# A change to a kernel

A Trainium2 kernel in raw Bass. Each change is traced through the code before it is run; then its result is given, and at the end why.

## The inputs

From the reference program:

~~~python
D_MODEL = 1024
BATCH = 1
SEQ = 256
DEPTH = 1
DEC_BATCH = 1
DEC_SEQ = 64
PAST_LEN = 128
CHUNK = 64
GLA_HEADS = 4
GLA_DK = D_MODEL // 2 // GLA_HEADS
GLA_DV = D_MODEL // GLA_HEADS
GLA_RANK = 16
GLA_GATE_NORM = 16.0
GLA_NORM_EPS = 1e-5
RWKV_HEAD = 64
RWKV_DIM = D_MODEL
RWKV_HEADS = RWKV_DIM // RWKV_HEAD
RWKV_W_RANK = 64
RWKV_A_RANK = 64
RWKV_G_RANK = 128
RWKV_GN_EPS = 64e-5
SSM_INNER = 2 * D_MODEL
SSM_HEADDIM = 64
SSM_HEADS = SSM_INNER // SSM_HEADDIM
SSM_GROUPS = 4
SSM_STATE = 128
SSM_CONV = 4
SSM_CONV_DIM = SSM_INNER + 2 * SSM_GROUPS * SSM_STATE
SSM_NORM_EPS = 1e-5
N_EXPERTS = 64
TOP_K = 8
N_EXPERT_GROUPS = 8
TOPK_GROUPS = 4
D_EXPERT = D_MODEL // 4
D_SHARED = D_EXPERT
ROUTED_SCALE = 2.5
MOE_BLOCK = 256
DN_ALPHA = (2.0 * DEPTH) ** 0.25
DN_BETA = (8.0 * DEPTH) ** -0.25
LN_EPS = 1e-5
N_GATE = 3 * D_MODEL
GLA_PROJ = 2 * GLA_HEADS * GLA_DK + 2 * GLA_HEADS * GLA_DV + GLA_RANK
SSM_PROJ = SSM_INNER + SSM_CONV_DIM + SSM_HEADS
~~~

The reference program's inputs, by name, type and shape:

~~~text
x_prompt: float32 [1, 256, 1024]
x_sample: float32 [1, 64, 1024]
state_gla: float32 [1, 1, 4, 128, 256]
state_rwkv: float32 [1, 1, 16, 64, 64]
state_rwkv_shift: float32 [1, 1, 1, 3328]
state_ssm: float32 [1, 1, 32, 64, 128]
state_ssm_conv: float32 [1, 1, 3, 3072]
ln_in_g: float32 [1024]
ln_in_b: float32 [1024]
w_in: float32 [1, 1024, 14640]
gla_wa2: float32 [1, 16, 512]
gla_ba: float32 [1, 512]
gla_norm_g: float32 [1, 256]
gla_wo: float32 [1, 1024, 1024]
rwkv_mu: float32 [1, 3328]
rwkv_w0: float32 [1, 1024]
rwkv_w2: float32 [1, 64, 1024]
rwkv_a0: float32 [1, 1024]
rwkv_a2: float32 [1, 64, 1024]
rwkv_g2: float32 [1, 128, 1024]
rwkv_k_k: float32 [1, 1024]
rwkv_k_a: float32 [1, 1024]
rwkv_r_k: float32 [1, 16, 64]
rwkv_ln_g: float32 [1, 1024]
rwkv_ln_b: float32 [1, 1024]
rwkv_wo: float32 [1, 1024, 1024]
ssm_conv_w: float32 [1, 4, 3072]
ssm_conv_b: float32 [1, 3072]
ssm_dt_bias: float32 [1, 32]
ssm_a_log: float32 [1, 32]
ssm_d: float32 [1, 32]
ssm_norm_g: float32 [1, 2048]
ssm_wo: float32 [1, 2048, 1024]
w_out: float32 [1, 1024, 1024]
ln1_g: float32 [1, 1024]
ln1_b: float32 [1, 1024]
w_router: float32 [1, 1024, 64]
router_bias: float32 [1, 64]
exp_w1: float32 [1, 64, 1024, 256]
exp_w3: float32 [1, 64, 1024, 256]
exp_w2: float32 [1, 64, 256, 1024]
sh_w1: float32 [1, 1024, 256]
sh_w3: float32 [1, 1024, 256]
sh_w2: float32 [1, 256, 1024]
ln2_g: float32 [1, 1024]
ln2_b: float32 [1, 1024]
~~~

## The kernel

This version passes the check below. Parts that the changes do not touch are left out, as marked.

~~~python
import concourse.bass as bass
from concourse import mybir
from contextlib import ExitStack
FP32 = mybir.dt.float32
I32 = mybir.dt.int32
ALU = mybir.AluOpType
ACT = mybir.ActivationFunctionType
AX = mybir.AxisListType
D = 1024
KT = D // 128
NTOK = 320
TT3 = 3
L = 64
NCH = NTOK // L
NPC = NCH - 1
HIST = 3
CW = HIST + L
# ... lines 18 to 20 left out
T_Z = 51
T_GLA = 67
T_GATE = 91
NT = 115
# ... lines 25 to 30 stand in the diff
N_RW = PRE + HEAD_R
N_S0 = N_RW + NCH * FILL
N_SSM = N_S0 + HEAD_S
N_G0 = N_SSM + NCH * FILL_S
N_GLA = N_G0 + HEAD_G
assert N_GLA + NPC * FILL_G == NT and N_S0 >= T_GLA and N_G0 >= T_GATE
V_MU, V_W0, V_A0, V_KK, V_KA, V_RK, V_LNG, V_LNB = 0, 26, 34, 42, 50, 58, 66, 74
V_BA, V_GNG, V_CW, V_CB, V_SNG, V_DSK, V_DTB, V_ALOG, V_TOK8 = 82, 86, 88, 184, 208, 224, 240, 241, 242
NV = 245
C_ID, C_ONE, C_BLK, C_M2, C_ML, C_E, C_RST, C_LH, C_PM, C_SEL, C_TRI, C_IOTA = (
    0, 128, 256, 384, 512, 576, 640, 1152, 1280, 1296, 1328, 1456)
NC = 1456 + NTOK
# ... lines 43 to 45 left out
NE, TOPK, NG, DE = 64, 8, 8, 256
CAP = 64
NP = NE // 2
SENT = NP - 2
NBLK = NTOK // CAP
FETCHED = (6, 11, 16, 21, 26)
SLOTS = NTOK * TOPK
MIX_ORDER = (0, 2, 3, 1)
STEP_ORDER = (0, 2, 1, 3)
MERGE_BANKS = ((0, 1, 2, 2), (3, 5, 4, 4))
def hybrid_layer(nc, io):
    ctx = ExitStack()
    with ctx:
        sems = {}
        def sem(name):
            if name not in sems:
                sems[name] = ctx.enter_context(nc.semaphore(name))
            return sems[name]
# ... lines 64 to 66 left out
        PS = ctx.enter_context(nc.psum_tensor("PS", [128, 8, 512], FP32))
        def sb(name, *shape):
            return ctx.enter_context(nc.sbuf_tensor(name, [128, *shape], FP32))
        CON = sb("constants", NC)
        VEC = sb("feature_vectors", NV)
        HISTS = sb("history", NT, 2, HIST)
        H0 = sb("h0", TT3, D)
        H0T = sb("h0T", KT, NTOK)
        REGION = sb("region", 53100 - (NC + NV + NT * 6 + TT3 * D + KT * NTOK))
# ... lines 76 to 78 left out
        at = [0]
# ... lines 80 to 89 left out
        def shaped(v, *shape):
            names = "abcd"[:len(shape)]
            if len(shape) <= 1:
                return v
            return v.rearrange(f"p ({' '.join(names)}) -> p {' '.join(names)}",
                               **{k: s for k, s in zip(names[1:], shape[1:])})
# ... lines 96 to 114 left out
        WR = take(RING, KT, 128)
        STG = take(RING, NCH, CW)
        OT = take(32, NTOK)
        mixer_base = at[0]
# ... lines 119 to 140 left out
        WSUM = [shaped(v, 4, KT // 2, 128) for v in (spare[:, 0:2048], tail)]
# ... lines 142 to 144 left out
        KH = KT // 2
        def quad_sum(b):
            return shaped(PS[:, b, 0:NTOK // 2], NCH, L // 2)
# ... lines 148 to 151 left out
        def pair_weights(p):
            return (EARLY, WR)[p // 2 % 2], 2 * (p % 2)
        def quad_out(i, j):
            return STG[:, i, :, HIST + 32 * j:HIST + 32 * j + 32]
        at[0] = mixer_base
# ... lines 157 to 160 left out
        T1, AB, LB, DT, AC, SELL = take(L), take(L), take(L), take(L), take(L), take(32)
# ... lines 162 to 165 left out
        assert at[0] <= REGION.shape[1], at[0]
        SUMS4 = [bank(0 if c == NPC else 3, 4, L, n=256) for c in range(NCH)]
        at[0] = mixer_base
        UG, UA, WA2 = take(24, L), take(L), take(512)
        T4, AB4, LB4, CS4, EG, EI, EE, QD, KI, KE, RG4 = (take(4, L) for _ in range(11))
        VT, KET, SCT, SG, O8, SQO, RR = take(4, 128), take(2, 128), take(2, L), take(4, 256), take(8, L), take(8, L), take(8, L)
# ... lines 172 to 177 stand in the diff
        W2 = [[v[:, 4096:6144] for v in pair] for pair in slot]
        ROWS = [shaped(REGION[:, (24576 if k < 3 else 0) + k % 3 * 4096:][:, 0:4096], 4, D) for k in range(6)]
# ... lines 180 to 189 stand in the diff
        assert at[0] <= REGION.shape[1], at[0]
        LN1 = Y
        LN2H = shaped(XE.rearrange("p a b -> p (a b)"), 2, 512)
        at[0] = 36864
        WRT, RB, SCO, CHO, TIE3 = take(KT, NE), take(NE), take(3, NE), take(3, NE), take(3, NE)
        SBI, CTOT = take(3, NE), take(NE)
        TOP, GSC, GM, CNT3 = take(3, NG, 8), take(3, 8), take(3, 8), take(3)
        assert at[0] <= 36864 + 768 + 1024
        HF = HISTS.rearrange("p a b c -> p (a b c)")
        TRK = shaped(HF[:, 0:192], 3, NE)
        HID, HIDT = HF[:, 0:256], shaped(HF[:, 256:512], 2, 128)
        HT = H0T.rearrange("p a b -> p (a b)")
# ... lines 202 to 207 stand in the diff
        IDX = ctx.enter_context(nc.sbuf_tensor("row_index", [128, 2], I32))
        FLAG = ctx.enter_context(nc.sbuf_tensor("overflow", [128, 1], I32))
        SKIP = 4096
        def sum_rows(e, k):
# ... lines 212 to 218 left out
                e.tensor_tensor(ACC[:, t, :], ACC[:, t, :], rw[:, 0], ALU.add)
            else:
                e.tensor_copy(ROWS[k][64:128, 0, 0:512], rw[:, 0, 512:D])
                e.drain()
# ... lines 223 to 229 stand in the diff
            e.wait_ge(sem("flag"), 1)
            return e.value_load(FLAG[0:1, 0:1], min_val=0, max_val=1)
        def rows_in_at(c):
            return c // 2 * 16 + (16 if c % 2 else 48)
        LNB = shaped(REGION[:, lnb_base:lnb_base + 2 * D], 2, D)
        BN = shaped(REGION[:, mixer_base + 2 * D:mixer_base + 2 * D + 36], 3, 2, 6)
        MV = shaped(REGION[:, mixer_base + 2 * D + 36:mixer_base + 2 * D + 42], 3, 2)
        RS = REGION[:, mixer_base + 2 * D + 42:mixer_base + 2 * D + 45]
        GBR = REGION[0:16, mixer_base + 2 * D + 48:mixer_base + 2 * D + 176]
        GB = REGION[:, mixer_base + 2 * D + 176:mixer_base + 2 * D + 192]
# ... lines 240 to 246 left out
        def _(sp):
            x = io['x'].rearrange("t p d -> p t d")
# ... lines 249 to 251 left out
            def weights(m, i, first=False):
                n = m * RING + i
                if not first:
                    sp.wait_ge(sem("tile_done"), n - RING + 1)
                sp.dma_start(WR[:, i, :, :], io['w_in'][n, :, :, :]).then_inc(sem(f"weights_in{i}"), 16)
            for i in range(RING):
                nc.sync.sem_inc(sem(f"weights_in{i}"), 48)
                weights(0, i, first=True)
            sp.dma_start(CON[:, 128:], io['consts'][:, 128:]).then_inc(sem("consts_in_or_rows_kept"), 16)
            sp.dma_start(VEC[:, :], io['vecs']).then_inc(sem("vectors_in"), 16)
            sp.dma_start(HISTS[:, :, :, :], io['hist']).then_inc(sem("vectors_in"), 16)
            def paired(p):
                ring, a = pair_weights(p)
                for k in range(2):
                    n = RING + 2 * p + k
                    if p > 1:
                        sp.wait_ge(sem("tile_done"), n - 2 * RING + 1)
                    landed = f"early_in_or_rows_in{a + k}" if ring is EARLY else f"weights_in{a + k}"
                    sp.dma_start(ring[:, a + k, :, :], io['w_in'][head_row(n), :, :, :]).then_inc(sem(landed), 16)
            for p in range(2):
                paired(p)
            for k in range(2):
                sp.dma_start(LNB[:, k, :], io['lnv'][k:k + 1, :].to_broadcast([128, D])).then_inc(sem("ln_in"), 16)
# ... lines 275 to 277 left out
            sp.dma_start(G2, io['small_w'][:, 2 * D:3 * D]).then_inc(sem("small_w_in"), 16)
            def paired_out(p):
                for n in (RING + 2 * p, RING + 2 * p + 1):
                    i = n % RING
                    if n < T_MISC:
                        sp.wait_ge(sem("tile_mixed"), n + 1)
                        sp.dma_start(ut[head_row(n), :, :, HIST:CW], CV[:, i]).then_inc(sem(f"store_done{i}"), 16)
                    elif n < T_XBC:
                        sp.wait_ge(sem("tile_moved"), n + 3)
                        sp.dma_start(ut[n, :, :, :], STG[:, i, :, :]).then_inc(sem(f"store_done{i}"), 16)
            def stored(e):
                for i in range(RING):
                    sp.wait_ge(sem(f"store_done{i}"), 16 * ((e - 1 - i) // RING + 2))
            def first_rows(a, e, landed):
                sp.dma_start(USS[:, 0, a:e], ut[a:e, :, 0, HIST:CW].rearrange("t p w -> p t w")).then_inc(sem(landed), 16)
# ... lines 293 to 313 left out
            def chunk_rows(c):
# ... lines 315 to 317 left out
                sp.dma_start(USS[:, c % 2], ut[0:26, :, c, HIST:CW].rearrange("t p w -> p t w")).then_inc(sem(f"rw_us{c % 2}"), 16)
# ... lines 319 to 321 left out
            def state_out(s):
                sp.wait_ge(sem("rw_state"), NPC + 1 + s)
                sp.dma_start(io['out_rwkv'][s], SS).then_inc(sem("state_out"), 16)
# ... lines 325 to 329 left out
            for s in range(2):
                sp.dma_start(io['out_shift'][s], SHO[:, s]).then_inc(sem("last_rows_out"), 16)
# ... lines 332 to 340 left out
            sp.dma_start(SS, io['st_rwkv']).then_inc(sem("state_in"), 16)
            fill_weights(NPC, range(RING, FILL))
            def conv_rows(c):
                if c > 0:
                    sp.wait_ge(sem("ss_bcs"), c + 1)
                sp.dma_start(XC, ut[T_XBC:T_XBC + 24, :, c, HIST:CW].rearrange("t p w -> p t w")).then_inc(sem("conv_in"), 16)
            def dt_rows(c):
                sp.wait_ge(sem("rows_free"), c + 1)
                sp.dma_start(UM, ut[T_MISC, :, c, HIST:CW]).then_inc(sem("rows_in"), 16)
# ... lines 350 to 358 left out
            for s in range(2):
                sp.dma_start(io['out_conv'][s], CVO[:, s]).then_inc(sem("last_rows_out"), 16)
# ... lines 361 to 363 left out
            for i in range(RING):
                sp.wait_ge(sem(f"store_done{i}"), 16 * (N_S0 // RING + 1))
            def z_rows(c):
                sp.wait_ge(sem("ss_z_free"), c + 1)
                sp.dma_start(UZ, ut[T_Z:T_Z + 16, :, c, HIST:CW].rearrange("t p w -> p t w")).then_inc(sem("ss_z_in"), 16)
# ... lines 369 to 378 left out
            sp.dma_start(io['out_ssm'][0], SN).then_inc(sem("state_out"), 16)
            sp.wait_ge(sem("state_out"), 48)
            sp.dma_start(SN, io['st_ssm']).then_inc(sem("state_in"), 16)
# ... lines 382 to 384 left out
            sp.dma_start(io['out_ssm'][1], SN).then_inc(sem("state_out"), 16)
            weights((N_GLA - 1) // RING, (N_GLA - 1) % RING)
            sp.wait_ge(sem("phase_over"), ENG * 3)
            sp.dma_start(WA2, io['small_w'][:, 3 * D:3 * D + 512]).then_inc(sem("small_w_in"), 16)
            for i in range(RING):
                sp.wait_ge(sem(f"store_done{i}"), 16 * ((T_GATE - 1 - i) // RING + 2))
            def gla(c):
                sp.wait_ge(sem("rows_free"), c + (NCH + 2))
                sp.dma_start(UA, ut[T_MISC, :, c, HIST:CW]).then_inc(sem("rows_in"), 16)
                sp.wait_ge(sem("gate_silu"), c + NCH)
                sp.dma_start(UG, ut[T_GLA:T_GLA + 24, :, c, HIST:CW].rearrange("t p w -> p t w")).then_inc(sem("rows_in"), 16)
                for f in range(FILL_G if c is not NPC else 0):
                    weights(c * (FILL_G // RING) + (N_GLA + f) // RING, (N_GLA + f) % RING)
            def gla_out(s):
                sp.wait_ge(sem("gl_state"), (NPC if s == 0 else NCH) + 1)
                sp.dma_start(io['out_gla'][s], SG).then_inc(sem("state_out"), 16)
                sp.wait_ge(sem("state_out"), 64 + 16 * (s + 1))
            for c in range(NPC):
                gla(c)
            gla(NPC)
# ... lines 405 to 412 stand in the diff
                mixer_weights(1, q, NT + 1 + k)
            for k in range(2):
                sp.dma_start(LN1[:, k, :], io['lnv'][2 + k:3 + k, :].to_broadcast([128, D])).then_inc(sem("ln_in"), 16)
            gla_out(1)
            sp.wait_ge(sem("phase_over"), ENG * 4)
            for i in range(RING):
                sp.wait_ge(sem(f"store_done{i}"), 16 * ((NT + RING - 1 - i) // RING + 1))
# ... lines 420 to 445 stand in the diff
            sp.dma_start(slot[1][1], io['moe_w'][NE, :, :]).then_inc(sem("x_rest_or_shared_in"), 16)
            def up_weights(e, r, i):
                sp.dma_start(W13[r][i], io['moe_w'][e, :, 0:4096]).then_inc(sem(f"weights_in{r}"), 16)
            def down_weights(e, r, i):
                sp.dma_start(W2[r][i], io['moe_w'][e, :, 4096:6144]).then_inc(sem(DOWN_IN[r]), 16)
# ... lines 451 to 470 left out
            for k in range(2):
                sp.dma_start(LN2[:, k, :], io['lnv'][4 + k:5 + k, :].to_broadcast([128, D])).then_inc(sem("ln_in"), 16)
            def rows_in(k):
# ... lines 474 to 478 left out
                sp.dma_start(ROWS[k][0:128 if k < 4 else 64], rows).then_inc(sem(f"early_in_or_rows_in{k}"), 16)
# ... lines 480 to 501 left out
            for k, t in enumerate((1, 0)):
                sp.wait_ge(sem("scaled"), k + 1)
                sp.dma_start(io['out_y'][t], ACC[:, t, :]).then_inc(sem("y_out"), 16)
            sp.wait_ge(sem("scaled"), TT3)
            for h in range(2):
                sp.dma_start(io['out_y'][2, 0:64, 512 * h:512 * h + 512], head(ACC, h)[:, 2, 0:512]).then_inc(sem("y_out"), 16)
            sp.wait_ge(sem("y_out"), 16 * (TT3 + 1))
        @block.tensor
        def _(pe):
            mm, turned = nc.tensor.matmul, nc.tensor.transpose
            def project_part(m, i, ks):
                n = m * RING + i
                if ks[0] == 0:
                    pe.wait_ge(sem(f"weights_in{i}"), (m + 1) * 16)
# ... lines 516 to 518 left out
                if ks[-1] == KT - 1:
                    last.then_inc(sem("tile_done"), 1)
            def project(m, i):
                project_part(m, i, range(KT))
            def project_pair(m, p):
                pair = m * 4 + p
                u = p % 2
                ring, a = pair_weights(p)
                b = a + 1
                X, Z, W = (quad_sum(3 * u + x) for x in range(3))
                def product(out, lhs, rhs, start, freed=False):
                    for k in range(KH):
                        last = mm(out, lhs(k), rhs(k), start=start and k == 0, stop=k == KH - 1, skip_group_check=True)
                        if freed and k < 2:
                            last.then_inc(sem("tile_done"), 1)
                    last.then_inc(sem("quad"), 1)
                for i in (a, b):
                    if p < 2:
                        pe.wait_ge(sem(f"early_in_or_rows_in{i}"), m * 16 + 16)
                    else:
                        pe.wait_ge(sem(f"weights_in{i}"), m * 16 + 80)
                pe.wait_ge(sem("quads_out"), pair + 1)
                product(X, lambda k: ring[:, a, k, :], lambda k: H0H[:, k, 0], True)
                product(Z, lambda k: ring[:, b, KH + k, :], lambda k: TSUM[:, 3, k], True)
                pe.wait_ge(sem("weights_summed"), pair + 1)
                pe.wait_ge(sem("quad_kept"), pair * 4 + 1)
                product(X, lambda k: WSUM[u][:, 1, k], lambda k: TSUM[:, 1, k], False)
                pe.wait_ge(sem("quad_kept"), pair * 4 + 2)
                product(Z, lambda k: ring[:, a, KH + k, :], lambda k: H0H[:, KH + k, 0], True)
                product(W, lambda k: WSUM[u][:, 0, k], lambda k: TSUM[:, 0, k], True, True)
                pe.wait_ge(sem("quad_kept"), pair * 4 + 3)
                product(X, lambda k: WSUM[u][:, 2, k], lambda k: TSUM[:, 2, k], False)
                pe.wait_ge(sem("quad_kept"), pair * 4 + 4)
# ... lines 552 to 575 left out
            for i in range(2):
                first_part(i, slice(128, NTOK)).then_inc(sem("tile_done"), 1)
            for i in range(2, RING):
                project(0, i)
            pe.wait_ge(sem("token_sums"), 1)
# ... lines 581 to 791 left out
            def gla(c):
# ... lines 793 to 809 left out
                if c is NPC:
                    pe.wait_ge(sem("tile_moved"), NT + 2)
# ... lines 812 to 848 left out
                if c is NPC:
                    pe.drain().then_inc(sem("phase_over"), 1)
                    merge_part(1, 0, 3)
                    merge_part(1, 2, 4)
            pe.wait_ge(sem("small_w_in"), 64)
            def merge_part(d, q, b):
                pe.wait_ge(sem(f"weights_in{q}"), d * 16 + 16 * ((NT + RING - 1 - q) // RING + 1))
                for k in range(KT):
                    last = mm(PS[:, b, 0:NTOK], WR[:, q, k, :], OT[:, 8 * q + k, :],
                              start=(k == 0 and q < 3), stop=(k == KT - 1 and q != 2))
                last.then_inc(sem("tile_done"), 1)
            for c in range(NPC):
# ... lines 861 to 883 stand in the diff
                              start=(k == 0), stop=(k == KT - 1))
            last.then_inc(sem("w_out_done"), 1)
            pe.wait_ge(sem("x_last_or_values_or_router_in"), 64)
            def w_out(t, h):
                for k in range(KT):
                    last = mm(PS[:, 2 * t + h, :], MG[:, k, t * 128:t * 128 + 128], WOUT[:, k, h * 512:h * 512 + 512],
# ... lines 890 to 896 left out
            def logits(t):
                pe.wait_ge(sem("h0T_ready"), EVICTED + TT3 - t)
                for k in range(KT):
                    for q in range(2 if t < 2 else 1):
                        o = t * 128 + 64 * q
                        last = mm(head(PS, q)[:, 2 * t, 0:NE], H0T[:, k, o:o + 64], WRT[:, k, :], start=(k == 0), stop=(k == KT - 1))
                last.then_inc(sem("logits"), 1)
            w13 = shaped(W13[1][1], KT, 512)
# ... lines 905 to 910 left out
            w_out(1, 1).then_inc(sem("w_out_done"), 1)
# ... lines 912 to 915 left out
            w_out(0, 1).then_inc(sem("w_out_done"), 1)
# ... lines 917 to 936 left out
            last.then_inc(sem("places"), 1)
# ... lines 938 to 980 left out
            def hidden(n, r, loads):
                pe.wait_ge(sem("x_left"), n + 2)
                pe.wait_ge(sem(f"weights_in{r}"), loads * 32 + 16 * mixer_loads(r))
# ... lines 984 to 1007 left out
            def combine(t, p, first=False, last=False):
                w = 128 if t < 2 else 64
                for h in range(2):
                    out = PS[:, back[t][h], :] if t < 2 else head(PS, h)[:, back[t][h], :]
                    done = mm(out, OH[:, p].rearrange("p a b -> p (a b)")[:, t * 128:t * 128 + w],
# ... lines 1013 to 1020 left out
            def fetched_half(n, h):
                if h == 0:
                    pe.wait_ge(sem("x_left"), n + 1)
                    pe.wait_ge(sem("fetched"), 16 * (FETCHED.index(n) + 1))
# ... lines 1025 to 1075 left out
        def _(act):
            def a_(out, in_, f, **kw):
                return nc.scalar.activation(out, in_, f, **kw)
# ... lines 1079 to 1103 left out
                act.wait_ge(sem("tile_done"), n + 1)
# ... lines 1105 to 1127 left out
                act.wait_ge(sem("quad"), 7 * p + made)
                a_(kept(p % 2, x), region, ACT.Copy)
                act.drain().then_inc(sem("quad_kept"), 1)
            def edges(n):
                i = n % RING
                act.wait_ge(sem(f"store_done{i}"), (n // RING + 1) * 16)
# ... lines 1134 to 1144 left out
            def paired_edges(p):
                act.wait_ge(sem("quads_out"), p + 3)
# ... lines 1147 to 1151 left out
            for p in range(PAIRS):
                X, Z, W = (quad_sum(3 * (p % 2) + x) for x in range(3))
# ... lines 1154 to 1238 left out
            act.drain().then_inc(sem("gates_ready"), 1)
            nc.scalar.sem_inc(sem("ss_bcs"), 1)
# ... lines 1241 to 1286 left out
            def gla(c):
# ... lines 1288 to 1294 left out
                a_(VT, bank(1, 4, 128), ACT.Copy)
# ... lines 1296 to 1311 left out
                fill(3)
                root(RG4, "variance", NCH + one, "rstd")
            for c in range(NPC):
# ... lines 1315 to 1326 stand in the diff
                w = 128 if t < 2 else 64
                act.wait_ge(sem("h_turned"), 2 * TT3 - t)
                a_(H0T[:, :, t * 128:t * 128 + w], banks(2 * t, 2, KT, 128)[:, :, 0:w], ACT.Copy)
                act.drain().then_inc(sem("h0T_ready"), 1)
            def score(t):
                w = 128 if t < 2 else 64
                act.wait_ge(sem("logits"), TT3 - t)
                a_(SCO[0:w, t, :], PS[0:w, 2 * t, 0:NE], ACT.Sigmoid)
# ... lines 1335 to 1348 left out
            nc.scalar.sem_inc(sem("x_left"), 1)
# ... lines 1350 to 1391 left out
        def _(dve):
            def tt(out, a, b, op):
                return dve.tensor_tensor(out, a, b, op)
# ... lines 1395 to 1399 left out
            mul, add, sub, mx = ALU.mult, ALU.add, ALU.subtract, ALU.max
            def layer_norm(X, t, g, b, n_ln, BN=BN, MV=MV, RS=RS, w=128, eps=1e-5):
                X, BN, MV, RS, g, b = X[0:w], BN[0:w], MV[0:w], RS[0:w], g[0:w], b[0:w]
# ... lines 1403 to 1462 left out
            nc.vector.sem_inc(sem("token_sums"), 1)
# ... lines 1464 to 1466 left out
            nc.vector.sem_inc(sem("quads_out"), 2)
# ... lines 1468 to 1475 left out
            def quads(p):
                u, a, b = p % 2, 2 * (p % 2), 2 * (p % 2) + 1
                X, Z, W = (quad_sum(3 * u + x) for x in range(3))
                dve.wait_ge(sem("quad"), 7 * p + 4)
                dve.wait_ge(sem("quad_kept"), 4 * p + 1)
                tt(quad_out(a, 0), kept(u, 0), Z, add)
                dve.wait_ge(sem("quad"), 7 * p + 6)
                dve.wait_ge(sem("quad_kept"), 4 * p + 4)
                for j in range(2):
                    tt(quad_out(b, j), kept(u, 2 + j), X, add)
                dve.wait_ge(sem("quad"), 7 * p + 7)
                tt(quad_out(a, 1), kept(u, 1), W, add)
                dve.drain().then_inc(sem("quads_out"), 1)
# ... lines 1489 to 1500 left out
            nc.vector.sem_inc(sem("rw_state"), 1)
# ... lines 1502 to 1687 left out
            def neg_exp_a():
                dve.wait_ge(sem("gates_ready"), 1)
                ts(NA, NA, -1.0, None, mul)
            nc.vector.sem_inc(sem("ss_z_free"), 1)
# ... lines 1692 to 1715 left out
            def ssm(c):
# ... lines 1717 to 1752 left out
                nc.vector.sem_inc(sem("ss_z_free"), 1)
# ... lines 1754 to 1779 left out
            nc.vector.sem_inc(sem("rows_free"), 1)
            nc.vector.sem_inc(sem("gl_out"), 1)
            def gla(c):
# ... lines 1783 to 1805 left out
                nc.vector.sem_inc(sem("rows_free"), 1)
# ... lines 1807 to 1831 left out
                tt(OT[:, 8:16, bass.ds(c * L, L)], O8, RR, mul)
# ... lines 1833 to 1838 left out
            def merge(d, of, done):
                dve.wait_ge(sem("tile_done"), done)
                dve.wait_ge(sem("gates_ready"), d + 2)
                b = [PS[:, k, 0:NTOK] for k in of]
                tt(MG[:, d, :], b[0], GTF[:, d + 8, :], mul)
                tt(MTMP[:, 0], b[1], GTF[:, d, :], mul)
                tt(MTMP[:, 1], b[2], GTF[:, d + 16, :], mul)
                dve.drain()
                tt(MG[:, d, :], MG[:, d, :], MTMP[:, 0], add)
                dve.drain()
                tt(MG[:, d, :], MG[:, d, :], MTMP[:, 1], add)
# ... lines 1850 to 1859 stand in the diff
            def h1(t):
                dve.wait_ge(sem("w_out_done"), TT3 - t)
                if t == 2:
# ... lines 1863 to 1872 left out
                nc.vector.sem_inc(sem("h_ready"), 1)
            def wide(ap, n):
                return ap.to_broadcast([128, TT3, n])
            def choose(out, x, th, k, tie, rank, n):
# ... lines 1877 to 1879 left out
                dve.tensor_reduce(CNT3, out, AX.X, add)
                for t in range(TT3):
                    dve.tensor_tensor_scan(rank[:, t], tie[:, t], CON[:, C_ONE:C_ONE + n], 0.0, add, mul)
# ... lines 1883 to 1932 left out
            nc.vector.sem_inc(sem("shared_free"), 2)
# ... lines 1934 to 1942 left out
            dve.wait_ge(sem("places"), 1)
# ... lines 1944 to 1963 left out
            for t in range(2):
# ... lines 1965 to 1967 left out
                nc.vector.sem_inc(sem("shared_free"), 1)
# ... lines 1969 to 1973 left out
            nc.vector.sem_inc(sem("shared_free"), 1)
            nc.vector.sem_inc(sem("y_left"), 1)
            nc.vector.sem_inc(sem("y_right"), 1)
            nc.vector.sem_inc(sem("rows_out"), 2)
# ... lines 1978 to 2018 left out
                dve.drain().then_inc(sem("y_left"), 1)
            def turned_back(p):
                ts(OH[:, p].rearrange("p a b -> p (a b)")[:, 0:NTOK], CON[:, C_IOTA:C_IOTA + NTOK], TKI[:, p:p + 1],
# ... lines 2022 to 2028 stand in the diff
                for i in range(2):
                    e = 2 * FETCHED[0] + i
                    step = 2 * (FETCHED[1] - FETCHED[0])
# ... lines 2032 to 2039 left out
            for n in range(NP):
# ... lines 2041 to 2043 left out
                if n + 2 in FETCHED:
                    nc.vector.sem_inc(sem("onehot"), 1)
# ... lines 2046 to 2080 left out
            with dve.If(more > 0):
                dve.memset(ROWS[0][:, 0, :], 0.0)
                dve.drain().then_inc(sem("cleared"), 1)
                with dve.Fori(0, NP) as m:
                    for b in range(NBLK - 1):
                        n = m * (NBLK - 1) + (NP + b)
                        onehot(m, b % 2, b + 1)
                        x_step(n, b % 2, True, True)
# ... lines 2089 to 2095 stand in the diff
            dve.drain()
            dve.wait_ge(sem("ln_in"), 96)
            for t in range(TT3):
                dve.bn_aggr(MV2[:, t, :], BN2[:, t, :, :].rearrange("p a b -> p (a b)"))
# ... lines 2100 to 2104 left out
            for t in (1, 0, 2):
# ... lines 2106 to 2109 left out
                stt(x, x, MV2[:, t, 0:1], gb[:, 0, :], sub, mul)
# ... lines 2111 to 2116 left out
        def _(pool):
            ptt, mul, add, sub = pool.tensor_tensor, ALU.mult, ALU.add, ALU.subtract
            flat = lambda x: x.rearrange("p a b -> p (a b)")
            def weight_sums(p):
                u = p % 2
                ring, a = pair_weights(p)
                b = a + 1
                S1, S2, S3, S4 = (flat(WSUM[u][:, x]) for x in range(4))
                A11, A12, A21, A22 = (flat(ring[:, i, k * KH:k * KH + KH, :]) for i in (a, b) for k in range(2))
                for i in (a, b):
                    if ring is EARLY:
                        pool.wait_ge(sem(f"early_in_or_rows_in{i}"), p // 4 * 16 + 16)
                    else:
                        pool.wait_ge(sem(f"weights_in{i}"), p // 4 * 16 + 80)
                if p > 1:
                    pool.wait_ge(sem("quad"), 7 * p - 7)
# ... lines 2133 to 2138 left out
                pool.drain().then_inc(sem("weights_summed"), 1)
# ... lines 2140 to 2152 left out
            nc.gpsimd.sem_inc(sem("rows_free"), 1)
# ... lines 2154 to 2189 left out
            def store(n):
                if T_XBC <= n < T_XBC + 24:
                    pool.wait_ge(sem("tile_mixed"), n)
                    pool.dma_start(ut[n, :, :, HIST:CW], CV[:, n % RING]).then_inc(sem(f"conv_stored{n % RING}"), 16)
# ... lines 2194 to 2200 left out
            for c in range(NCH):
                pool.wait_ge(sem("ss_xs"), c + 1)
                if c > 0:
                    pool.wait_ge(sem("ss_yz"), c)
# ... lines 2205 to 2211 stand in the diff
                pool.wait_ge(sem("y_right"), n + 2)
                nc.gpsimd.sem_inc(sem("rows_taken"), 1)
                fetched = isinstance(n, int) and n in FETCHED
                places = IDXF[:, FETCHED.index(n):FETCHED.index(n) + 1] if fetched else IDX[:, p:p + 1]
                pool.indirect_dma_start(slots[:, :], bass.IndirectOffsetOnAxis(ap=places, axis=0),
# ... lines 2217 to 2219 left out
                nc.gpsimd.sem_inc(sem("rows_out"), 1)
# ... lines 2221 to 2228 left out
            for n in range(SENT):
                if n in (3, *FETCHED[:-1]):
                    fetch_rows((3, *FETCHED).index(n))
                scatter(n // 2, n % 2, n)
            more = overflowed(pool)
            with pool.If(more > 0):
                pool.wait_ge(sem("tokens"), TT3)
                nc.gpsimd.sem_inc(sem("rows_out"), 2)
# ... lines 2237 to 2267 left out
def _layout(i):
# ... lines 2269 to 2291 left out
    for at, name in ((V_MU, 'rwkv_mu'), (V_W0, 'rwkv_w0'), (V_A0, 'rwkv_a0'), (V_KK, 'rwkv_k_k'), (V_KA, 'rwkv_k_a'),
                     (V_RK, 'rwkv_r_k'), (V_LNG, 'rwkv_ln_g'), (V_LNB, 'rwkv_ln_b'), (V_BA, 'gla_ba'),
                     (V_GNG, 'gla_norm_g'), (V_CB, 'ssm_conv_b'), (V_SNG, 'ssm_norm_g')):
# ... lines 2295 to 2313 left out
    wo = np.zeros((8, 4, 128, 8, 128), f)
# ... lines 2315 to 2319 left out
    a['w_out'] = np.ascontiguousarray(_tiles(g['w_out'], D)[0])
# ... lines 2321 to 2342 left out
def kernel(**inputs):
# ... lines 2344 to 2349 left out
    io = {k: nc.dram_tensor(k, v.shape, _mybir.dt.from_np(v.dtype), kind="ExternalInput").ap() for k, v in a.items()}
    for n, s in _OUTS:
        io['out_' + n] = nc.dram_tensor('out_' + n, s, _mybir.dt.float32, kind="ExternalOutput").ap()
# ... lines 2353 to 2365 left out
~~~

## The check

Each version is built for the chip and then run in the instruction-level simulator with its race detector on. The run must end, and the outputs must be finite and agree with the reference within bounds. A version can fail by a data race, a semaphore race, a deadlock, NaN or inf, wrong values, a read of memory that it has not written, or a refusal by the build. The simulator fills memory that was never written with NaN and refuses most reads of bytes that still belong to an earlier tile.

## Change 1, to the kernel above

~~~diff
--- before.py
+++ after.py
@@ -25,6 +25,9 @@
 RING = 4
 PRE = 28
 PAIRS = (PRE - RING) // 2
+UNITS = 12
+UNIT_ORDER = (0, 2, 3, 1)
+GATE_OF = (8, 0, 16, 16)
 HEAD_R, FILL = 4, 8
 HEAD_S, FILL_S = 4, 4
 HEAD_G, FILL_G = 3, 4
@@ -172,6 +175,7 @@
         mixer_end = max(at[0], 24576)
         at[0] = mixer_base
         GT = take(24, NCH, L)
+        gates_end = at[0]
         GTF = GT.rearrange("p t c w -> p t (c w)")
         slot = [[REGION[:, (2 * r + i) * 6144:(2 * r + i) * 6144 + 6144] for i in range(2)] for r in range(3)]
         W13 = [[v[:, 0:4096] for v in pair] for pair in slot]
@@ -180,10 +184,12 @@
         assert mixer_base + 24 * NTOK <= mixer_end
         at[0] = mixer_end
         MG, MTMP, WOUT = take(8, NTOK), take(2, NTOK), take(KT, D)
+        wout_end = at[0]
         assert at[0] <= 36864
         at[0] = 36864
         OH, XE, Y, ACC = take(2, 3, 128), take(KT, 128), take(2, D), take(3, D)
         PLACE, INFO, SIL, GA = take(3, NE), take(3, 2 * NE), take(256), take(2)
+        acc_end = 36864 + 768 + KT * 128 + 2 * D + 3 * D + 3 * NE + 6 * NE + 256
         TKI, BN2, MV2, RS2 = take(2), take(3, 2, 6), take(3, 2), take(3)
         CNT, FLAGW = take(1), take(1)
         BN1, MV1, RS1 = BN2, MV2, RS2
@@ -202,6 +208,34 @@
         SHID, LN2 = shaped(HT[:, 0:2 * NTOK], 2, NTOK), shaped(HT[:, 0:2 * D], 2, D)
         XR, OHF = HT[:, 0:D], shaped(HT[:, 2 * D:2 * D + 384], 3, 128)
         INFOF = shaped(HT[:, 2 * D + 384:2 * D + 474], 3, len(FETCHED), 2, 3)
+        PIECE = 4 * 160
+        acc_base = 36864 + 768 + KT * 128 + 2 * D
+        assert acc_base + 6 * PIECE <= acc_end and RING * NCH * CW >= 2 * PIECE
+        STGF = STG.rearrange("p a b c -> p (a b c)")
+        places = {0: [REGION[:, acc_base + k * PIECE:][:, 0:PIECE] for k in range(3)],
+                  2: [REGION[:, acc_base + k * PIECE:][:, 0:PIECE] for k in range(3, 6)],
+                  3: [HT[:, k * PIECE:(k + 1) * PIECE] for k in range(3)],
+                  1: [HT[:, 3 * PIECE:4 * PIECE], STGF[:, 0:PIECE], STGF[:, PIECE:2 * PIECE]]}
+        OTS = {q: OT[:, 8 * q:8 * q + 8].rearrange("p k (h w) -> p k h w", h=2) for q in range(4)}
+        MSUM = {q: [shaped(places[q][0], KH, 160), shaped(places[q][1], KH, 160), OTS[q][:, 0:KH, 1],
+                    shaped(places[q][2], KH, 160)] for q in range(4)}
+        sum_at = ((gates_end, gates_end + 512, wout_end), (36864, 36864 + 512, 36864 + 1024))
+        assert gates_end + 1024 <= mixer_end and wout_end + 512 <= 36864 and 1536 <= 768 + KT * 128
+        USUM = [[shaped(REGION[:, o:o + 512], KH, 128) for o in offs] for offs in sum_at]
+        UKEPT = [HF[:, 0:640], MTMP.rearrange("p a b -> p (a b)")]
+        WOS = WOUT.rearrange("p a b -> p (a b)")[:, 0:4 * KT * 128].rearrange("p (r k f) -> p r k f", r=RING, k=KT)
+        def unit_weights(u):
+            if u in (0, 1, 4, 5):
+                return WOS, (2 * (u % 2), 2 * (u % 2) + 1), (u // 4 + PAIRS // 4 + 1) * 16
+            n = {2: 0, 3: 0, 6: 1, 7: 1, 8: 2, 9: 2, 10: 3, 11: 3}[u]
+            return WR, ((0, 2), (3, 1))[u % 2], n
+        def unit_in(u, i):
+            ring, _, n = unit_weights(u)
+            if ring is WOS:
+                return f"early_in_or_rows_in{i}", n
+            return f"weights_in{i}", 16 * ((NT + RING - 1 - i) // RING + 3 + n)
+        def unit_feature(u):
+            return 2 + u // 4 * 2, UNIT_ORDER[u % 4]
         GAF = ctx.enter_context(nc.sbuf_tensor("fetched_gates", [128, len(FETCHED)], FP32))
         IDXF = ctx.enter_context(nc.sbuf_tensor("fetched_places", [128, len(FETCHED)], I32))
         TOKF = ctx.enter_context(nc.sbuf_tensor("fetched_tokens", [128, len(FETCHED)], I32))
@@ -223,7 +257,7 @@
                 e.tensor_tensor(ACC[:, 2, 0:512], ACC[:, 2, 0:512], ROWS[k][:, 0, 0:512], ALU.add)
             return e.drain()
         def mixer_loads(q):
-            return (NT + RING - 1 - q) // RING + 8
+            return (NT + RING - 1 - q) // RING + 6
         DOWN_IN = ("weights_in3", "gates_in0", "gates_in1")
         DOWN_BASE = (16 * mixer_loads(3), 192, 192)
         def overflowed(e):
@@ -405,8 +439,16 @@
             def mixer_weights(d, q, done):
                 sp.wait_ge(sem("tile_done"), done)
                 sp.dma_start(WR[:, q, :, :], io['wo'][d, q, :, :, :]).then_inc(sem(f"weights_in{q}"), 16)
+            def load_unit(u, done):
+                d, q = unit_feature(u)
+                ring, slots_of, _ = unit_weights(u)
+                for k, i in enumerate(slots_of):
+                    sp.wait_ge(sem("tile_done"), done[k])
+                    sp.dma_start(ring[:, i, :, :], io['wo'][d + k, q, :, :, :]).then_inc(sem(unit_in(u, i)[0]), 16)
             for q in MIX_ORDER:
                 mixer_weights(0, q, NT)
+            for u in range(2):
+                load_unit(u, (NT, NT))
             gla_out(0)
             sp.dma_start(SG, io['st_gla']).then_inc(sem("state_in"), 16)
             for k, q in enumerate(MIX_ORDER[:3]):
@@ -420,26 +462,26 @@
             def gates(d, p):
                 for g in range(3):
                     sp.dma_start(GT[:, 8 * g + d, :, :], ut[T_GATE + 8 * g + d, :, :, HIST:CW]).then_inc(sem(f"gates_in{p}"), 16)
-            def merge_weights(d, of):
-                for q in of:
-                    k = STEP_ORDER.index(q)
-                    mixer_weights(d + (q != 1), q, d * 4 + (NT + k))
-            def merge_loads(d, p):
-                sp.wait_ge(sem("gates_ready"), d)
-                gates(d, p)
-                merge_weights(d, STEP_ORDER)
+            def freed(u):
+                return NT + 2 * RING + 2 * u + 2
             gates(0, 0)
-            merge_weights(1, STEP_ORDER[:2])
+            load_unit(2, (NT + 4, NT + 5))
             gates(1, 1)
-            merge_weights(1, STEP_ORDER[2:])
-            sp.dma_start(WOUT, io['w_out']).then_inc(sem("w_out_in"), 16)
-            with sp.Fori(1, 3) as d2:
-                for p in range(2):
-                    merge_loads(d2 * 2 + p, p)
-            merge_loads(6, 0)
-            sp.wait_ge(sem("gates_ready"), 7)
-            gates(7, 1)
-            merge_weights(7, (1,))
+            mixer_weights(1, 1, NT + 6)
+            for d in (2, 3):
+                sp.wait_ge(sem("gates_ready"), d - 1)
+                gates(d, d % 2)
+            load_unit(3, (NT + 7, NT + 8))
+            for u in range(4, UNITS):
+                if u == 8:
+                    sp.wait_ge(sem("tile_done"), freed(5))
+                    sp.dma_start(WOUT, io['w_out']).then_inc(sem("w_out_in"), 16)
+                old = u - 4 if u < 8 else u - 2
+                load_unit(u, (freed(old), freed(old)))
+                if u < 8:
+                    sp.wait_ge(sem("gates_ready"), u - 1)
+                    gates(u, u % 2)
+            sp.wait_ge(sem("tile_done"), freed(UNITS - 1))
             sp.dma_start(WRT, io['w_router']).then_inc(sem("x_last_or_values_or_router_in"), 16)
             sp.dma_start(RB, io['router_bias'].to_broadcast([128, NE])).then_inc(sem("x_last_or_values_or_router_in"), 16)
             sp.wait_ge(sem("merged"), 8)
@@ -861,23 +903,45 @@
                 gla(c)
             gla(NPC)
             pe.wait_ge(sem("phase_over"), ENG * 4)
-            def merge_step(d, p):
-                pe.wait_ge(sem("merged"), d)
-                for q in STEP_ORDER:
-                    merge_part(d + (q != 1), q, (MERGE_BANKS[p] if q == 1 else MERGE_BANKS[1 - p])[q])
+            def merge_unit(u):
+                p, q = PAIRS + u, UNIT_ORDER[u % 4]
+                ring, (a, b), _ = unit_weights(u)
+                X, Z, W = (PS[:, 3 * (u % 2) + x, 0:160] for x in range(3))
+                S1, S2, S4 = USUM[u % 2]
+                def product(out, lhs, rhs, start, freed=False):
+                    for k in range(KH):
+                        last = mm(out, lhs(k), rhs(k), start=start and k == 0, stop=k == KH - 1, skip_group_check=True)
+                        if freed and k < 2:
+                            last.then_inc(sem("tile_done"), 1)
+                    last.then_inc(sem("quad"), 1)
+                for i in (a, b):
+                    pe.wait_ge(sem(unit_in(u, i)[0]), unit_in(u, i)[1])
+                pe.wait_ge(sem("quads_out"), p + 1)
+                product(X, lambda k: ring[:, a, k, :], lambda k: OTS[q][:, k, 0], True)
+                product(Z, lambda k: ring[:, b, KH + k, :], lambda k: MSUM[q][3][:, k], True)
+                pe.wait_ge(sem("weights_summed"), p + 1)
+                pe.wait_ge(sem("quad_kept"), p * 4 + 1)
+                product(X, lambda k: S2[:, k], lambda k: MSUM[q][1][:, k], False)
+                pe.wait_ge(sem("quad_kept"), p * 4 + 2)
+                product(Z, lambda k: ring[:, a, KH + k, :], lambda k: OTS[q][:, KH + k, 0], True)
+                product(W, lambda k: S1[:, k], lambda k: MSUM[q][0][:, k], True)
+                pe.wait_ge(sem("quad_kept"), p * 4 + 3)
+                product(X, lambda k: ring[:, b, k, :], lambda k: MSUM[q][2][:, k], False, True)
+                pe.wait_ge(sem("quad_kept"), p * 4 + 4)
+                product(W, lambda k: S4[:, k], lambda k: OTS[q][:, KH + k, 1], False)
             merge_part(0, 1, 1)
             merge_part(1, 3, 4)
-            for q in STEP_ORDER:
-                merge_part(1 + (q != 1), q, MERGE_BANKS[q == 1][q])
-            with pe.Fori(1, 3) as d2:
-                for p in range(2):
-                    merge_step(d2 * 2 + p, p)
-            merge_step(6, 0)
-            merge_part(7, 1, MERGE_BANKS[1][1])
-            pe.wait_ge(sem("merged"), 7)
+            merge_part(1, 1, 5)
+            pe.wait_ge(sem("merged"), 1)
+            pe.wait_ge(sem("token_sums"), 2)
+            merge_unit(0)
+            pe.wait_ge(sem("merged"), 2)
+            pe.wait_ge(sem("token_sums"), 3)
+            for u in range(1, UNITS):
+                merge_unit(u)
             pe.wait_ge(sem("w_out_in"), 16)
             for k in range(KT):
-                if k == KT - 1:
+                if k == KT - 2:
                     pe.wait_ge(sem("merged"), 8)
                 for h in range(2):
                     last = mm(head(PS, h)[:, 6 + h, :], MG[:, k, 256:NTOK], WOUT[:, k, h * 512:h * 512 + 512],
@@ -1315,12 +1379,27 @@
                 gla(c)
             gla(NPC)
             meet(act, 4)
-            with act.Fori(0, 4) as d2:
-                for p in range(2):
-                    act.wait_ge(sem(f"gates_in{p}"), d2 * 48 + 48)
-                    g = GTF.rearrange("p (g d) w -> p g d w", g=3)[:, :, d2 * 2 + p, :]
-                    a_(g, g, ACT.Sigmoid)
-                    act.drain().then_inc(sem("gates_ready"), 1)
+            def open_gates(d):
+                act.wait_ge(sem(f"gates_in{d % 2}"), d // 2 * 48 + 48)
+                g = GTF.rearrange("p (g d) w -> p g d w", g=3)[:, :, d, :]
+                a_(g, g, ACT.Sigmoid)
+                act.drain().then_inc(sem("gates_ready"), 1)
+            def keep_unit(u, made, x, region):
+                act.wait_ge(sem("quad"), 7 * (PAIRS + u) + made)
+                a_(UKEPT[u % 2][:, 160 * x:160 * x + 160], region, ACT.Copy)
+                act.drain().then_inc(sem("quad_kept"), 1)
+            for d in range(4):
+                open_gates(d)
+            act.wait_ge(sem("merged"), 2)
+            for u in range(UNITS):
+                X, Z, W = (PS[:, 3 * (u % 2) + x, 0:160] for x in range(3))
+                act.wait_ge(sem("quads_out"), PAIRS + u + 1)
+                keep_unit(u, 1, 0, X)
+                keep_unit(u, 2, 2, Z)
+                keep_unit(u, 3, 1, X)
+                keep_unit(u, 5, 3, W)
+                if 1 <= u <= 4:
+                    open_gates(u + 3)
             def h1_root(t):
                 root(RS1[:, t:t + 1], "ln_var", 2 * TT3 - t, "ln_rstd")
             def h1_turned(t):
@@ -1850,10 +1929,37 @@
                 dve.drain().then_inc(sem("merged"), 1)
             dve.tensor_copy(H0[64:128, 2, 512:D], H0[0:64, 2, 512:D])
             merge(0, (6, 1, 7), NT + 6)
-            with dve.Fori(0, 3) as d2:
-                for p in range(2):
-                    merge(d2 * 2 + (p + 1), MERGE_BANKS[1 - p], d2 * 8 + (4 * p + NT + 10))
-            merge(7, MERGE_BANKS[1], NT + 32)
+            merge(1, MERGE_BANKS[1], NT + 8)
+            def unit_out(u):
+                p, (d, q) = PAIRS + u, unit_feature(u)
+                X, Z, W = (PS[:, 3 * (u % 2) + x, 0:160] for x in range(3))
+                K = UKEPT[u % 2]
+                part = lambda x: K[:, 160 * x:160 * x + 160]
+                dve.wait_ge(sem("quad"), 7 * p + 4)
+                dve.wait_ge(sem("quad_kept"), 4 * p + 1)
+                tt(part(0), part(0), Z, add)
+                dve.wait_ge(sem("quad"), 7 * p + 6)
+                dve.wait_ge(sem("quad_kept"), 4 * p + 4)
+                for x in (2, 3):
+                    tt(part(x), part(x), X, add)
+                dve.wait_ge(sem("quad"), 7 * p + 7)
+                tt(part(1), part(1), W, add)
+                dve.drain()
+                dve.wait_ge(sem("gates_ready"), d + 3)
+                gate = GTF[:, d + GATE_OF[q]:d + GATE_OF[q] + 2, :].rearrange("p a b -> p (a b)")
+                out = MG[:, d:d + 2, :].rearrange("p a b -> p (a b)")
+                if q == UNIT_ORDER[0]:
+                    tt(out, K, gate, mul)
+                    dve.drain().then_inc(sem("quads_out"), 1)
+                    return
+                tt(K, K, gate, mul)
+                dve.drain()
+                tt(out, out, K, add)
+                dve.drain().then_inc(sem("quads_out"), 1)
+                if q == UNIT_ORDER[3]:
+                    nc.vector.sem_inc(sem("merged"), 2)
+            for u in range(UNITS):
+                unit_out(u)
             dve.wait_ge(sem("ln_in"), 64)
             dve.memset(SCO, 0.0)
             dve.drain().then_inc(sem("score_room_or_fetch_onehot"), 1)
@@ -2022,7 +2128,7 @@
                    None, ALU.is_equal)
                 dve.drain().then_inc(sem("turned_back"), 1)
             def add_rows(k):
-                dve.wait_ge(sem(f"early_in_or_rows_in{k}"), 64)
+                dve.wait_ge(sem(f"early_in_or_rows_in{k}"), 96)
                 sum_rows(dve, k)
             onehot(1, 1, 0)
             for t in range(TT3):
@@ -2089,7 +2195,7 @@
                         hid_step(n)
                         y_step(n, b % 2)
                 for k in range(6):
-                    dve.wait_ge(sem(f"early_in_or_rows_in{k}"), 80 if k < 4 else 16)
+                    dve.wait_ge(sem(f"early_in_or_rows_in{k}"), 112 if k < 4 else 16)
                     sum_rows(dve, k)
                 for t in range(TT3):
                     stats(t)
@@ -2205,7 +2311,50 @@
                 pool.tensor_tensor(XD, XS_, vec(V_DSK, 16, L), ALU.mult)
                 pool.drain().then_inc(sem("ss_xd"), 1)
             meet(pool, 3)
+            halves = lambda x: x.rearrange("p k w -> p (k w)")
+            def token_sums(q):
+                B11, B12, B21, B22 = (OTS[q][:, k * KH:k * KH + KH, h] for k in range(2) for h in range(2))
+                T1, T2, _, T4 = MSUM[q]
+                ptt(T1, B12, B11, sub)
+                pool.drain()
+                ptt(T2, B22, T1, sub)
+                pool.drain()
+                ptt(T4, B21, T2, sub)
+                pool.drain()
+            def token_sum_in_place(q, done):
+                pool.wait_ge(sem("tile_done"), done)
+                ptt(MSUM[q][2], OTS[q][:, KH:, 1], MSUM[q][2], sub)
+                pool.drain()
+            def unit_sums(u):
+                p = PAIRS + u
+                ring, (a, b), _ = unit_weights(u)
+                A11, A12, A21, A22 = (ring[:, i, k * KH:k * KH + KH, :] for i in (a, b) for k in range(2))
+                S1, S2, S4 = USUM[u % 2]
+                for i in (a, b):
+                    pool.wait_ge(sem(unit_in(u, i)[0]), unit_in(u, i)[1])
+                if u > 1:
+                    pool.wait_ge(sem("quad"), 7 * p - 7)
+                ptt(S1, A21, A22, add)
+                pool.drain()
+                ptt(A21, A11, A21, sub)
+                ptt(S2, S1, A11, sub)
+                pool.drain()
+                ptt(S4, A12, S2, sub)
+                pool.drain().then_inc(sem("weights_summed"), 1)
+            for q in (0, 2):
+                token_sums(q)
             meet(pool, 4)
+            unit_sums(0)
+            token_sum_in_place(0, NT + 4)
+            nc.gpsimd.sem_inc(sem("token_sums"), 1)
+            unit_sums(1)
+            for q, done in ((2, NT + 5), (3, NT + 7), (1, NT + 8)):
+                if q != 2:
+                    token_sums(q)
+                token_sum_in_place(q, done)
+                nc.gpsimd.sem_inc(sem("token_sums"), 1)
+            for u in range(2, UNITS):
+                unit_sums(u)
             last_slot = pool.to_reg(SLOTS - 1)
             def scatter(m, p, n):
                 pool.wait_ge(sem("y_left"), n + 2)
~~~

### Trace

**Step 1. Hunks in order.**
- Constants: `UNITS = 12`, `UNIT_ORDER`, `GATE_OF`.
- `gates_end`, `wout_end`, `acc_end`: address marks only.
- New views: `places`, `OTS`, `MSUM`, `USUM`, `UKEPT`, `WOS`, plus helpers `unit_weights`, `unit_in`, `unit_feature`. They alias ACC, H0T, STG, OT, HISTS, MTMP, WOUT, the bytes from `gates_end` and from `wout_end`, and the bytes from 36864.
- `mixer_loads`: +8 becomes +6.
- SP: `load_unit`, early loads of units 0 and 1, and a new schedule with `freed(u)`, WOUT at u = 8, WRT after unit 11.
- PE: `merge_unit` on banks 0-2 or 3-5; semaphores quad, quads_out, quad_kept, weights_summed, token_sums, tile_done.
- ACT: `open_gates`, `keep_unit`.
- DVE: `unit_out`; merged rises by 2 for each feature pair.
- DVE row waits: 64 becomes 96, 80 becomes 112.
- Pool: `token_sums`, `token_sum_in_place`, `unit_sums`.

**Step 2. Weight counts.** Do the new waits match the loads? NT = 115, so after the projections slots 0, 1, 2 stand at 29 loads and slot 3 at 28. `mixer_weights(0, q)` and d = 1 add two. The WR units (2, 3, 6 to 11) add four per slot, awaited at `+ 3 + n` for n = 0..3. The total is +6, equal to the new `mixer_loads`. EARLY used three loads per slot (12 pairs, half of them in EARLY), hence 48. Unit 0 waits for 64 and unit 4 for 80, and row loads then reach 96 and 112 for k < 4. gates_in stays at 4 x 48 = 192. The counts agree.

**Step 3. Space.** ACC begins at 36864 + 768 + 1024 + 2048 = 40704. Six pieces of 640 take 3840; ACC, PLACE, INFO and SIL hold 3072 + 192 + 384 + 256 = 3904. STG holds 4·5·67 = 1340, and 1280 is needed. HF has 115·6 = 690 columns against 640. MTMP is exactly 640, and H0T's 2560 equals four pieces. `gates_end + 1024 <= mixer_end` holds: 15676 + 7680 + 1024 = 24380, and `mixer_end` is at least 24576.

**Step 4. First merges and their banks.** The printed tail gives `merge_part(1,0,3)` as tile_done NT+4 and (1,2,4) as NT+5; then (0,1,1) is NT+6, (1,3,4) is NT+7 and (1,1,5) is NT+8. `merge(1, MERGE_BANKS[1], NT + 8)` reads 3, 5, 4, which are q0, q1 and q2+q3. Unit 0 writes banks 0-2 after `merged` 1, which covers DVE's read of bank 1. Unit 1 writes banks 3-5 after `merged` 2. Later reuse goes through `quads_out` p+1: it starts at 2 with 12 pairs, so unit u waits until unit u-2 is out. That closes the bank question.

**Step 5. Token sums.** Could unit 2 (q = 3) read MSUM before Pool writes it, since PE waits only for token_sums 3? For u = 2, `weights_summed` p+1 must arrive before T2 is read, and Pool runs `unit_sums(2)` after all four in-place sums. But unit 2's first Z product reads `MSUM[q][3]` ahead of that wait. It waits for `quads_out` PAIRS+3, which is unit 0 out, and that says nothing of Pool's q = 3 sums. On PE's queue, unit 1's own `weights_summed` wait covers only `unit_sums(1)`, which precedes `token_sums(3)`. So unit 2's Z with T4 of q = 3 has no printed wait behind Pool's write. Unit 3 (q = 1) is safe: PE has passed unit 2's `weights_summed` wait, which follows all the sums. Does anything else order unit 2? `token_sums` value 3 is reached after q0 and q2 (DVE's initial 1, then 2, 3); q3 makes 4. No printed line supplies that edge. T4 for q = 3 lies in HT at 2·PIECE.

**Step 6. Slot release.** Does `freed(u)` mean that both slots have been read? tile_done is NT+8 when unit 0 begins, and `freed(0)` = 115+8+0+2 = NT+10. The increments sit in

`product(X, lambda k: ring[:, b, k, :], lambda k: MSUM[q][2][:, k], False, True)`

with `if freed and k < 2: last.then_inc(sem("tile_done"), 1)`. KH = 4, so the increments fire when k = 0 and k = 1 finish. Matmuls k = 2 and k = 3 come after both, and they read `ring[:, b, 2]` and `ring[:, b, 3]`, the Pool-made A21 difference in slot b.

In `project_pair` the freed product reads `WSUM[u][:, 0, k]`, not the ring, and every ring read precedes it. Here the ring itself is the operand.

**Step 7. Follow SP.** For u = 4, old = 0 and `load_unit(4, (freed(0), freed(0)))` waits for NT+10, starts slot 0, waits for the same NT+10, and starts `ring[:, 1, :, :]`. Slot 1 is unit 0's b. Its DMA covers k = 0..7, columns k = 2 and 3 included. SP waits on no quad or quad_kept in between. The Trainium skill's TensorE page says matmuls complete in program order, so tile_done from k = 1 covers earlier reads only; it orders nothing after it.

Middle trip: u = 8 has old = 6, loads WR slots (0, 2), waits for `freed(6)`, and writes slot 2 while unit 6's k = 2, 3 may be reading it. WOUT's load waits for `freed(5)`, and unit 5's b is WOS slot 3, inside WOUT, with the same gap. Last trip: u = 11 has old = 9 and writes slot 1, again the b of the old unit. The slot a loads are sound, because the last read of a (`Z` with `KH + k`) comes before X on PE.

DMA latency would probably leave the matmuls finished in time, so the values may come out right, but no semaphore orders the two accesses. The race detector judges the ordering.

**Step 8. Remaining places.** WRT's 512 and RB's 64 floats after `freed(11)` overlay USUM[1]'s S1 and S2, whose reads precede the freed product; S4 sits at +1024, beyond both. The final MG reads for k = 0..5 are covered by unit 11's `quads_out` wait (units 0..9 out), and k = 6, 7 by `merged` 8. `unit_sums` reuses USUM after quad 7p-7, which is unit u-2 complete. UKEPT's reuse is guarded by ACT's `quads_out` wait. Pool touches only SBUF operands, and each DVE add takes at most one PSUM input.

**Step 9. Weighing.** No deadlock appears: each awaited total is reached. Two unordered pairs stand. The first met is Pool's MSUM write for q = 3 against unit 2's early Z read. The plainest is the reload of slot b against matmuls k = 2, 3, which recurs for units 4 to 11. Both are data races, and the second is unordered on every schedule. The forecast is a report from the race detector.

Verdict before the run: it fails with a data race (chance of passing: 5 in 100).

### Result

The version failed with a semaphore race.

~~~text
SemaphoreRace: SP (I-523) increments semaphore 146:gates_in0 from 48 to 64 and is not ordered after Activation (I-10464)'s wait for it >= 48, which can be met by SP (I-510) (incremented it to 16), SP (I-511) (incremented it to 32), SP (I-512) (incremented it to 48) and also by SP (I-511) (incremented it to 32), SP (I-512) (incremented it to 48) and this update: on hardware the wait may pass after either.
~~~

## Trying a fix

SP's third batch of gates raises `gates_in0` from 48 to 64 without being ordered after Activation's wait for 48 in `open_gates(0)`. `merge` waits for `gates_ready` at d + 2, so the count is 1 before any gate opens, and `open_gates(d)` makes it d + 2. For d = 2, SP's `d - 1` waits for 1, which holds already. Batch d needs batch d - 2 opened, which is count d. The `u - 1` wait is equally one short. Steps 5 and 6 found two further gaps: unit 2 reads T4 with no wait for `token_sums` 4, and `freed` fires before ring reads k = 2, 3. Also, `token_sums(1)` writes STG with no printed order after the last stores; tile_done NT + 8 supplies it, through SP's `store_done` waits and the load of slot 1.

~~~diff
--- before.py
+++ after.py
@@ -470,5 +470,5 @@
             mixer_weights(1, 1, NT + 6)
             for d in (2, 3):
-                sp.wait_ge(sem("gates_ready"), d - 1)
+                sp.wait_ge(sem("gates_ready"), d)
                 gates(d, d % 2)
             load_unit(3, (NT + 7, NT + 8))
@@ -480,5 +480,5 @@
                 load_unit(u, (freed(old), freed(old)))
                 if u < 8:
-                    sp.wait_ge(sem("gates_ready"), u - 1)
+                    sp.wait_ge(sem("gates_ready"), u)
                     gates(u, u % 2)
             sp.wait_ge(sem("tile_done"), freed(UNITS - 1))
@@ -927,7 +927,7 @@
                 product(W, lambda k: S1[:, k], lambda k: MSUM[q][0][:, k], True)
                 pe.wait_ge(sem("quad_kept"), p * 4 + 3)
-                product(X, lambda k: ring[:, b, k, :], lambda k: MSUM[q][2][:, k], False, True)
+                product(X, lambda k: ring[:, b, k, :], lambda k: MSUM[q][2][:, k], False)
                 pe.wait_ge(sem("quad_kept"), p * 4 + 4)
-                product(W, lambda k: S4[:, k], lambda k: OTS[q][:, KH + k, 1], False)
+                product(W, lambda k: S4[:, k], lambda k: OTS[q][:, KH + k, 1], False, True)
             merge_part(0, 1, 1)
             merge_part(1, 3, 4)
@@ -939,4 +939,6 @@
             pe.wait_ge(sem("token_sums"), 3)
             for u in range(1, UNITS):
+                if u == 2:
+                    pe.wait_ge(sem("token_sums"), 4)
                 merge_unit(u)
             pe.wait_ge(sem("w_out_in"), 16)
@@ -2351,4 +2353,5 @@
             for q, done in ((2, NT + 5), (3, NT + 7), (1, NT + 8)):
                 if q != 2:
+                    pool.wait_ge(sem("tile_done"), done)
                     token_sums(q)
                 token_sum_in_place(q, done)
~~~

Each gate batch now follows Activation's wait on the previous batch of its semaphore. The last W product reads no ring slot, so its two increments cover every ring read, and tile_done still ends at NT + 32. No cycle appears: batches 6 and 7 need `open_gates(4)` and `open_gates(5)`, which follow units 1 and 2, and Pool's added wait needs only the first merges. The remaining risk is an overlap or a count in unprinted lines. Chance of passing: 77 in 100.

The patched version passed the check.

It was not run on a chip. The gate waits cure the reported fault. The wait for T4, the moved increments for slot b and Pool's wait for STG were not tested alone, so the run does not show which of them the check needs. The one for STG also rests on left-out lines, which may already hold such an order. Moving the `freed` increments holds SP's reload of both slots until the last W product has begun. Pool's new wait also holds `token_sums(3)`, which writes no STG.

## Why change 1 failed

The deciding rule is in the message and in the Trainium skill's DMA page: with two DMAs in flight on one semaphore, the later one's early increments can fill the count before the earlier has landed. A chip can therefore let ACT take the sigmoid of gates that have not landed; no chip run shows how often. Before the change, `merge_loads` waited for `gates_ready` at d, which protected this pair.

The trace in hindsight. No step ran SP's new gate waits. Step 1 names only "a new schedule", and near its end step 2 says "gates_in stays at 4 x 48 = 192", which checks the final total but not which increments can meet an intermediate wait. Step 9's "Two unordered pairs stand" took that list as complete, and its "The first met" was wrong: the report came on the gate loads. The verdict was right that the version fails, but it named a data race, and the report is of a semaphore race on a pair that no step named.

The printed code sufficed: `neg_exp_a` waiting for `gates_ready` at 1, the `d + 3` in `unit_out`, and above all the removed `sp.wait_ge(sem("gates_ready"), d)` beside the added `d - 1`.

Steps 5 to 7 recount correctly, and their pairs lie unordered in the printed code. The message names neither. The patched version orders both, so no run shows whether the check would have reported them once the gate waits were right.

To carry over. When a DMA schedule that reuses one semaphore is rewritten, run each guarding wait with the guard semaphore's value from earlier phases included, and check that the next load's increment is ordered after the consumer's wait, or after the increments which that wait counts. Either order is enough, and it races only when it has neither. A matching final total shows neither.
